# A change to a kernel

A Trainium2 kernel in Tile. Each change is traced through the code before it is run; then its result is given, and at the end why.

## The inputs

From the reference program:

~~~python
D_MODEL = 1024
BATCH = 1
SEQ = 1024
DEPTH = 1
MIX_WIDTH = D_MODEL
N_MIXERS = 4
GROUP_WIDTH = MIX_WIDTH // N_MIXERS
ATT_HEADS = 4
ATT_VDIM = GROUP_WIDTH // ATT_HEADS
ATT_QK = ATT_VDIM // 2
Q_BLOCK = 128
CONV_WIDTH = 31
CONV_GROUPS = 4
FNET_GROUPS = 4
SGU_CHUNK = 128
SGU_GROUPS = 4
D_FF = 4 * D_MODEL
EPS = 1e-6
A_COLS = 3 * GROUP_WIDTH
B_COLS = 2 * GROUP_WIDTH
C_COLS = GROUP_WIDTH
D_COLS = 2 * GROUP_WIDTH
IN_COLS = A_COLS + B_COLS + C_COLS + D_COLS
kernel_name = "hybrid_parallel_mixer_encoder"
_first_inputs = setup_inputs
_narrow_inputs = setup_inputs
~~~

The reference program's inputs, by name, type and shape:

~~~text
x: float32 [1, 1024, 1024]
norm1_g: float32 [1, 1024]
w_in: float32 [1, 1024, 2048]
lam_q1: float32 [1, 32]
lam_k1: float32 [1, 32]
lam_q2: float32 [1, 32]
lam_k2: float32 [1, 32]
subln_g: float32 [1, 64]
conv_dw_w: float32 [1, 31, 256]
conv_dw_b: float32 [1, 256]
conv_ln_g: float32 [1, 256]
conv_ln_b: float32 [1, 256]
conv_pw_w: float32 [1, 256, 256]
conv_pw_b: float32 [1, 256]
fnet_w: float32 [1, 4, 64, 64]
fnet_b: float32 [1, 256]
sgu_ln_g: float32 [1, 256]
sgu_ln_b: float32 [1, 256]
sgu_w: float32 [1, 4, 128, 128]
sgu_b: float32 [1, 4, 128]
w_out: float32 [1, 1024, 1024]
norm2_g: float32 [1, 1024]
w_up: float32 [1, 1024, 4096]
w_down: float32 [1, 4096, 1024]
final_g: float32 [1024]
~~~

## The kernel

This version passes the check below.

~~~python
import math
from contextlib import ExitStack
import numpy as np
import concourse.bass as bass
import concourse.tile as tile
from concourse import mybir
from concourse.masks import make_identity
F32 = mybir.dt.float32
F32R = mybir.dt.float32r
BF16 = mybir.dt.bfloat16
AF = mybir.ActivationFunctionType
ALU = mybir.AluOpType
AX = mybir.AxisListType
PSUM = bass.MemoryType.PSUM
DRAM = bass.MemoryType.DRAM
P = 128
S = 1024
D = 1024
NB = 8
HEADS = 4
TAPS = 31
PAD = 15
DFF = 4096
EPS = 1e-6
SCALE = 32 ** -0.5
LAM_INIT = 0.8 - 0.6 * math.exp(-0.3 * 0)
HALF = math.sqrt(0.5)
NVEC = 77
SL = 44
F15 = 3
G = 1
class Trunk:
    def __init__(self, ctx, tc, io):
        self.tc, self.nc, self.io = tc, tc.nc, io
        self.sb = ctx.enter_context(tc.tile_pool(name="sb", bufs=1))
        self.ps = ctx.enter_context(tc.tile_pool(name="ps", bufs=1, space=PSUM))
        self.dr = ctx.enter_context(tc.tile_pool(name="dr", bufs=1, space=DRAM))
        self.n = 0
        self.turn = 0
        self.wturn = 0
        self.pinned = False
        self.ticks = 0
        self.side = {}
        self.fillers = []
    def t(self, tag, shape, dt=F32, bufs=1):
        self.n += 1
        return self.sb.tile(shape, dt, tag=tag, name=f"{tag}_{self.n}", bufs=bufs)
    def big(self):
        self.n += 1
        return self.ps.tile([P, 1024], F32, tag="big", name=f"big_{self.n}", bufs=2)
    def sm(self, tag="sm"):
        self.n += 1
        return self.ps.tile([P, 512], F32, tag=tag, name=f"{tag}_{self.n}", bufs=3 if tag == "sm" else 1)
    def bank(self, tags):
        self.turn += 1
        return self.sm(tags[self.turn % len(tags)])
    def small(self, w, bufs=8):
        return self.t(f"c{w}", [P, w], F32, bufs=bufs)
    def at(self, tick, *fns):
        self.side.setdefault(tick, []).extend(fns)
    def tick(self):
        for f in self.side.pop(self.ticks, []):
            f()
        self.ticks += 1
    def fill(self, n=1):
        for _ in range(n):
            if self.fillers:
                self.fillers.pop(0)()
    def mm(self, *a, **k):
        self.tc.keep_in_program_order(self.nc.tensor.matmul(*a, **k))
    def tr(self, out, in_):
        self.tc.keep_in_program_order(self.nc.tensor.transpose(out, in_, self.ident))
    def split(self, src, hi, lo, eng=None):
        self.pin(self.nc.scalar.copy(hi, src))
        self.pin((eng or self.nc.vector).tensor_tensor(lo, src, hi.bitcast(F32), op=ALU.subtract))
    def pin(self, inst):
        if self.pinned:
            self.tc.keep_in_program_order(inst)
    def mm3(self, out, lh, ll, rh, rl, start, stop):
        self.mm(out, lh, rh, start=start, stop=False)
        self.mm(out, lh, rl, start=False, stop=False)
        self.mm(out, ll, rh, start=False, stop=stop)
    def power(self, out, in_, w):
        self.pin(self.nc.gpsimd.tensor_tensor(out, in_, self.mhalf[:, :w], op=ALU.pow))
    def rstd_of(self, ss, n, w=1):
        v = self.small(w)
        self.pin(self.nc.vector.tensor_scalar(v, ss, 1.0 / n, EPS, op0=ALU.mult, op1=ALU.add))
        r = self.small(w)
        self.power(r, v, w)
        return r
    def biased(self, src, b, hi, lo):
        self.nc.scalar.activation(hi, src, AF.Identity, bias=b)
        self.nc.vector.scalar_tensor_tensor(lo, src, b, hi.bitcast(F32), op0=ALU.add, op1=ALU.subtract)
    def wslots(self):
        self.wturn ^= 1
        return [f"W{4 * self.wturn + x}" for x in range(4)]
    def weights(self, dram, j):
        slots = self.wslots()
        w, todo = [], []
        for h in range(2):
            hi = self.t(slots[h], [P, 4, 256], F32R)
            lo = self.t(slots[2 + h], [P, 4, 256], F32R)
            st = self.t("stg", [P, 4, 256], F32, bufs=3)
            self.pin(self.nc.sync.dma_start(st, dram[j, :, 4 * h:4 * h + 4, :]))
            todo.append(lambda eng=self.nc.gpsimd, st=st, hi=hi, lo=lo: self.split(st, hi, lo, eng))
            w += [(hi[:, k, :], lo[:, k, :]) for k in range(4)]
        return w, todo
    def constants(self):
        nc, io = self.nc, self.io
        self.ident = self.t("ident", [P, P])
        make_identity(self.tc.nc, self.ident)
        self.mhalf = self.t("mhalf", [P, 32])
        nc.vector.memset(self.mhalf, -0.5)
        self.vec = self.t("vec", [P, NVEC])
        nc.sync.dma_start(self.vec, io["vec"])
        self.identb = self.t("identb", [P, P], BF16)
        nc.vector.tensor_copy(self.identb, self.ident)
        self.fold = self.t("fold", [P, 64])
        nc.vector.tensor_copy(self.fold[0:64], self.ident[0:64, 0:64])
        nc.vector.tensor_copy(self.fold[64:128], self.ident[64:128, 64:128])
        self.diag = self.t("diag", [P, HEADS, P], BF16)
        nc.gpsimd.dma_start(self.diag, io["diag"])
        v = self.vec
        self.dw_w = [v[:, 0:31], v[:, 31:62]]
        self.dw_b = [v[:, 62 + i:63 + i] for i in range(2)]
        self.ln_g = [v[:, 64 + i:65 + i] for i in range(2)]
        self.ln_b = [v[:, 66 + i:67 + i] for i in range(2)]
        self.pw_b = [v[:, 68 + i:69 + i] for i in range(2)]
        self.fn_b = [v[:, 70 + i:71 + i] for i in range(2)]
        self.subln = v[:, 72:73]
        self.sgu_b = [v[:, 73 + i:74 + i] for i in range(4)]
        self.qst = self.dr.tile([8, 112, S], F32, name="qst", tag="qst")
        self.kst = self.dr.tile([8, 112, S], F32, name="kst", tag="kst")
        self.vst = self.dr.tile([HEADS, P, NB, P], F32, name="vst", tag="vst")
    def bias_rows(self):
        keep = self.tc.keep_in_program_order
        for m in range(8):
            keep(self.nc.sync.dma_start(self.qst[m, 96:112, :], self.io["qbias"][m // 2]))
            keep(self.nc.sync.dma_start(self.kst[m, 96:112, :], self.io["kbias"]))
    def lam(self):
        nc, io = self.nc, self.io
        lv = self.t("lamv", [P, 4, 32])
        keep = self.tc.keep_in_program_order
        keep(nc.sync.dma_start(lv, io["lamv"].partition_broadcast(P)))
        keep(nc.vector.tensor_tensor(lv[:, 0:2, :], lv[:, 0:2, :], lv[:, 2:4, :], op=ALU.mult))
        d = self.small(2)
        nc.vector.tensor_reduce(d, lv[:, 0:2, :], axis=AX.X, op=ALU.add)
        e = self.small(2)
        nc.scalar.activation(e, d, AF.Exp)
        self.neglam = self.t("neglam", [P, 1])
        nc.vector.tensor_scalar(self.neglam, e[:, 1:2], -LAM_INIT, None, op0=ALU.add)
        nc.vector.tensor_tensor(self.neglam, self.neglam, e[:, 0:1], op=ALU.subtract)
    def norm(self, xt, xn, gain):
        nc = self.nc
        ss = self.small(1)
        self.pin(nc.scalar.activation(xn, xt, AF.Square, accum_out=ss))
        r = self.rstd_of(ss, D)
        self.pin(nc.vector.scalar_tensor_tensor(xn, xt, r, gain, op0=ALU.mult, op1=ALU.mult))
    def transposed(self, tags):
        return [[self.t(tags[2 * q + x], [P, 2, 512], F32R) for x in range(2)] for q in range(4)]
    def xb(self, x, k, tb):
        return self.xt[tb // 4][k // 2][x][:, k % 2, tb % 4 * P:tb % 4 * P + P]
    def transpose_in(self, xn, tb, qs, banks):
        pvs = [pt.rearrange("p (k t) -> p k t", k=2) for pt in banks]
        for q, pv in zip(qs, pvs):
            for i, x in enumerate(xn):
                for k in range(2):
                    c = 2 * q + k
                    self.tr(pv[:, k, i * P:(i + 1) * P], x[:, c * P:(c + 1) * P])
        ts = slice(tb % 4 * P, tb % 4 * P + 2 * P)
        for q, pv in zip(qs, pvs):
            hi, lo = self.xt[tb // 4][q]
            self.split(pv, hi[:, :, ts], lo[:, :, ts])
    def columns(self):
        w = self.ahead
        if self.groups:
            self.ahead, todo = self.weights(self.io["w_in"], self.groups.pop(0))
            for f in todo:
                f()
        return w
    def cols_transposed(self, w, j):
        out = self.big()
        cs = slice(j * P, j * P + P)
        for h in range(2):
            ts = slice(512 * h, 512 * h + 512)
            for k in range(8):
                hi, lo = self.xt[h][k // 2]
                self.mm3(out[:, ts], w[k][0][:, cs], w[k][1][:, cs], hi[:, k % 2, :], lo[:, k % 2, :], k == 0, k == 7)
                if k % 4 == 3:
                    self.tick()
        return out
    def cols_tokens(self, w, tb):
        out = self.sm()[:, 0:256]
        for k in range(8):
            self.mm3(out, self.xb(0, k, tb), self.xb(1, k, tb), w[k][0], w[k][1], k == 0, k == 7)
        return out
    def phase_x(self):
        nc, io = self.nc, self.io
        self.xt = [self.transposed([f"X{8 * h + x}" for x in range(8)]) for h in range(2)]
        xt = [self.t(f"T{tb}", [P, D]) for tb in range(NB)]
        xn = [self.t(f"T{8 + tb}", [P, D]) for tb in range(NB)]
        gain = self.t("gain", [P, D])
        self.pinned = True
        for tb in range(NB):
            self.pin(nc.sync.dma_start(xt[tb], io["x"][tb * P:(tb + 1) * P, :]))
            if tb == 1:
                self.pin(nc.sync.dma_start(gain, io["norm1_g"].partition_broadcast(P)))
                w, todo = self.weights(io["w_in"], self.groups.pop(0))
        for tb in (0, 1):
            self.norm(xt[tb], xn[tb], gain)
        todo[0]()
        for g in (0, 2, 4, 6):
            if g > 0:
                self.mixer_d_u(w, range(max(g - 3, 0), g - 1))
            if 0 < g < 6:
                for tb in (g + 2,):
                    self.norm(xt[tb], xn[tb], gain)
            pt = self.big()
            banks = [pt[:, :512], pt[:, 512:], self.sm("av"), self.sm()]
            self.transpose_in(xn[g:g + 2], g, range(4), banks)
            if g == 0:
                todo[1](nc.vector)
                self.norm(xt[2], xn[2], gain)
            if g < 6:
                self.norm(xt[g + 3], xn[g + 3], gain)
        self.mixer_d_u(w, (5,))
        self.ahead = None
        self.columns()
        self.pinned = False
        self.mixer_d_u(w, (6, 7))
    def mixer_d_u(self, w, tbs):
        if self.ticks == 0:
            self.u = [self.t(f"T{17 + h}", [P, 4, 256]) for h in range(2)]
        for tb in tbs:
            pt = self.cols_tokens(w, tb)
            self.pin(self.nc.scalar.copy(self.u[tb // 4][:, tb % 4, :], pt))
            self.tick()
    def mixer_d_v(self):
        nc, io = self.nc, self.io
        gb = self.t("stg", [P, 2, 256], F32, bufs=3)
        nc.sync.dma_start(gb, io["sgu_gb"].partition_broadcast(P))
        w = self.columns()
        self.vh = [self.t(("T19", "T20")[h], [P, 4, 256], F32R) for h in range(2)]
        self.vl = [self.t(f"T{16 - 16 * h}", [P, 4, 256], F32R) for h in range(2)]
        dv = [self.t(f"T{7 + h}", [P, 4, 256]) for h in range(2)]
        for tb in range(NB):
            h, i = divmod(tb, 4)
            pt = self.cols_tokens(w, tb)
            nc.scalar.copy(dv[h][:, i, :], pt)
            if i == 0:
                mv = self.t("c8", [P, 2, 4], F32, bufs=8)
            st6 = self.small(6)
            nc.vector.bn_stats(st6, dv[h][:, i, :])
            nc.vector.bn_aggr(mv[:, :, i], st6)
            if i == 3:
                var = self.small(4)
                nc.vector.tensor_scalar(var, mv[:, 1, :], EPS, None, op0=ALU.add)
                r = self.small(4)
                self.power(r, var, 4)
                for x in range(4):
                    vt = dv[h][:, x, :]
                    nc.vector.tensor_scalar(vt, vt, mv[:, 0, x:x + 1], r[:, x:x + 1], op0=ALU.subtract, op1=ALU.mult)
                for x, op in enumerate((ALU.mult, ALU.add)):
                    nc.gpsimd.tensor_tensor(dv[h], dv[h], gb[:, x, :].unsqueeze(1).broadcast_to([P, 4, 256]), op=op)
                self.split(dv[h], self.vh[h], self.vl[h])
            self.tick()
    def mixer_d_load(self):
        nc, io = self.nc, self.io
        self.sguw = self.t("T15", [P, 2, 4, P], F32R)
        st = self.t("stg", [P, 4, P], F32, bufs=3)
        nc.sync.dma_start(st, io["sgu_wT"])
        self.split(st, self.sguw[:, 0], self.sguw[:, 1])
    def mixer_d_gate(self, g):
        nc = self.nc
        pt = self.bank(("av", "sm"))
        ps = pt.rearrange("p (n c) -> p n c", n=8)
        gs = slice(64 * g, 64 * g + 64)
        for h in range(2):
            self.mm3(ps[:, 4 * h:4 * h + 4, :], self.sguw[:, 0, g, :], self.sguw[:, 1, g, :],
                     self.vh[h][:, :, gs], self.vl[h][:, :, gs], True, True)
        for h in range(2):
            ug = self.u[h][:, :, gs]
            nc.vector.scalar_tensor_tensor(ug, ps[:, 4 * h:4 * h + 4, :], self.sgu_b[g], ug, op0=ALU.add, op1=ALU.mult)
    def mixer_d_out(self, c, h):
        if c == h == 0:
            tags = ["T7", "T8", "T5", "T6"]
            self.yd = [[self.t(tags[2 * i + x], [P, S], F32R) for x in range(2)] for i in range(2)]
        pt = self.bank(("av", "sm"))
        for i in range(4):
            self.tr(pt[:, i * P:(i + 1) * P], self.u[h][:, i, c * P:(c + 1) * P])
        ts = slice(512 * h, 512 * h + 512)
        self.split(pt, self.yd[c][0][:, ts], self.yd[c][1][:, ts])
    def mixer_b_cols(self):
        nc = self.nc
        w = self.columns()
        sig = [self.t(f"T{13 + c}", [P, S]) for c in range(2)]
        for c in range(2):
            g = self.cols_transposed(w, c)
            nc.scalar.activation(sig[c], g, AF.Sigmoid)
        w = self.columns()
        self.z, self.acc = [], []
        for c in range(2):
            z = self.t(f"T{1 + c}", [P, S + 2 * PAD])
            nc.gpsimd.memset(z[:, 0:PAD], 0.0)
            nc.gpsimd.memset(z[:, PAD + S:], 0.0)
            a = self.cols_transposed(w, c)
            nc.vector.tensor_tensor(z[:, PAD:PAD + S], a, sig[c], op=ALU.mult)
            self.z.append(z)
    def conv_tap(self, c, j):
        nc, z = self.nc, self.z[c]
        if j == 0:
            self.acc.append(self.t(f"T{3 + c}", [P, S]))
            nc.vector.tensor_scalar(self.acc[c], z[:, 0:S], self.dw_w[c][:, 0:1], self.dw_b[c], op0=ALU.mult, op1=ALU.add)
        else:
            nc.vector.scalar_tensor_tensor(self.acc[c], z[:, j:j + S], self.dw_w[c][:, j:j + 1], self.acc[c],
                                           op0=ALU.mult, op1=ALU.add)
    def mixer_b_load(self):
        nc, io = self.nc, self.io
        self.pw = self.t("T1", [P, 2, 2, 256], F32R)
        st = self.t("stg", [P, 2, 256], F32, bufs=3)
        nc.sync.dma_start(st, io["conv_pw_w"])
        self.split(st, self.pw[:, 0], self.pw[:, 1])
    def mixer_b_norm(self, q):
        nc = self.nc
        if q == 0:
            self.xc = [self.t(("T0", "T16")[h], [P, 4, 256]) for h in range(2)]
            self.sq = self.t("T2", [P, 2, 2, 256])
        pt = self.sm("av")
        for i in range(2):
            for c in range(2):
                tb = 2 * q + i
                self.tr(pt[:, (2 * i + c) * P:(2 * i + c + 1) * P], self.acc[c][:, tb * P:(tb + 1) * P])
        pv = pt.rearrange("p (n c) -> p n c", c=64)
        mu = self.small(8)
        nc.vector.tensor_reduce(mu, pv, axis=AX.X, op=ALU.add)
        nc.vector.tensor_scalar(mu, mu, 1.0 / 64, None, op0=ALU.mult)
        x = self.xc[q // 2][:, 2 * (q % 2):2 * (q % 2) + 2, :].rearrange("p i (g c) -> p (i g) c", c=64)
        nc.vector.tensor_tensor(x, pv, mu.unsqueeze(2).broadcast_to([P, 8, 64]), op=ALU.subtract)
        s2 = self.sq[:, q % 2].rearrange("p i (g c) -> p (i g) c", c=64)
        nc.scalar.activation(s2, x, AF.Square)
        var = self.small(8)
        nc.vector.tensor_reduce(var, s2, axis=AX.X, op=ALU.add)
        rs = self.rstd_of(var, 64, 8)
        nc.vector.tensor_tensor(x, x, rs.unsqueeze(2).broadcast_to([P, 8, 64]), op=ALU.mult)
    def mixer_b_silu(self, c, h):
        nc = self.nc
        if c == h == 0:
            self.zh = [self.t(f"T{12 + i}", [P, S], F32R) for i in range(2)]
            self.zl = [self.t(f"T{3 + i}", [P, S], F32R) for i in range(2)]
        pt = self.bank(("av", "sm"))
        for i in range(4):
            self.tr(pt[:, i * P:(i + 1) * P], self.xc[h][:, i, c * P:(c + 1) * P])
        z2 = self.sq.rearrange("p a b c -> p (a b c)")[:, 512 * (c % 2):512 * (c % 2) + 512]
        nc.scalar.activation(z2, pt, AF.Silu, bias=self.ln_b[c], scale=self.ln_g[c])
        ts = slice(512 * h, 512 * h + 512)
        self.split(z2, self.zh[c][:, ts], self.zl[c][:, ts])
    def mixer_b_out(self, c, h):
        if c == h == 0:
            tags = ["T17", "T18", "T9", "T10"]
            self.yb = [[self.t(tags[2 * i + x], [P, S], F32R) for x in range(2)] for i in range(2)]
        pt = self.sm()
        ts = slice(512 * h, 512 * h + 512)
        cs = slice(c * P, c * P + P)
        for k in range(2):
            self.mm3(pt, self.pw[:, 0, k, cs], self.pw[:, 1, k, cs], self.zh[k][:, ts], self.zl[k][:, ts], k == 0, k == 1)
        self.biased(pt, self.pw_b[c], self.yb[c][0][:, ts], self.yb[c][1][:, ts])
    def qk_cols(self, which):
        nc = self.nc
        w = self.columns()
        dst = (self.qst, self.kst)[which]
        for j in range(2):
            ps = self.cols_transposed(w, j)
            hi = self.t("stg", [P, S], F32R, bufs=3)
            lo = self.t("stg", [P, S], F32R, bufs=3)
            if which == 0:
                nc.scalar.activation(hi, ps, AF.Copy, scale=SCALE)
                nc.vector.scalar_tensor_tensor(lo, ps, SCALE, hi.bitcast(F32), op0=ALU.mult, op1=ALU.subtract)
                rows = (hi, hi, lo)
            else:
                self.split(ps, hi, lo)
                rows = (hi, lo, hi)
            for m in range(4):
                for r in range(3):
                    nc.sync.dma_start(dst[4 * j + m, 32 * r:32 * r + 32, :], rows[r][32 * m:32 * m + 32, :].bitcast(F32))
    def v_cols(self):
        nc = self.nc
        w = self.columns()
        for tb in range(NB):
            pt = self.cols_tokens(w, tb)
            vv = self.t("avs", [P, HEADS, P], F32R, bufs=2)
            src = pt.rearrange("p (h c) -> p h c", h=HEADS)
            self.split(src, vv[:, :, 0:64], vv[:, :, 64:128])
            nc.sync.dma_start(self.vst[:, :, tb, :].rearrange("h p x -> p h x"), vv.bitcast(F32))
            self.tick()
    def mixer_c_cols(self):
        w = self.columns()
        tags = ["T9", "T10", "T11", "T12"]
        self.ct = [[self.t(tags[2 * c + x], [P, S], F32R) for x in range(2)] for c in range(2)]
        for c in range(2):
            ps = self.cols_transposed(w, c)
            self.split(ps, self.ct[c][0], self.ct[c][1])
    def mixer_c_load(self):
        nc, io = self.nc, self.io
        self.fc = self.t("T14", [P, 2, P], F32R)
        nc.gpsimd.dma_start(self.fc, io["dft_ch"])
        self.nyq = self.t("nyq", [P, 2], F32R)
        nc.gpsimd.dma_start(self.nyq, io["nyq"])
    def mixer_c_channels(self, q):
        if q == 0:
            self.x1 = [self.t(("T13", "T0")[h], [P, 4, 256]) for h in range(2)]
        pt = self.sm()
        for i in range(2):
            ts = slice((2 * q + i) * P, (2 * q + i + 1) * P)
            for c in range(2):
                self.mm3(pt[:, 256 * i + c * P:256 * i + (c + 1) * P], self.ct[c][0][:, ts], self.ct[c][1][:, ts],
                         self.fc[:, 0, :], self.fc[:, 1, :], True, True)
        self.nc.scalar.copy(self.x1[q // 2][:, 2 * (q % 2):2 * (q % 2) + 2, :], pt.rearrange("p (i c) -> p i c", i=2))
    def mixer_c_eight(self):
        nc, io = self.nc, self.io
        tt, stt = nc.vector.tensor_tensor, nc.vector.scalar_tensor_tensor
        x1 = self.x1
        sa = self.t("T9", [P, 4, 256])
        da = self.t("T10", [P, 4, 256])
        tt(sa, x1[0], x1[1], op=ALU.add)
        tt(da, x1[0], x1[1], op=ALU.subtract)
        em = self.t("T14", [P, 4, 256])
        c0 = self.t("T17", [P, 4, 256])
        c1 = self.t("T18", [P, 4, 256])
        tt(em[:, 0:2, :], sa[:, 0:2, :], sa[:, 2:4, :], op=ALU.add)
        tt(c0[:, 2:4, :], sa[:, 0:2, :], sa[:, 2:4, :], op=ALU.subtract)
        tt(c0[:, 0, :], em[:, 0, :], em[:, 1, :], op=ALU.add)
        tt(c0[:, 1, :], em[:, 0, :], em[:, 1, :], op=ALU.subtract)
        self.csh = [self.t(x, [P, 4, 256], F32R) for x in ("T11", "T12")]
        self.csl = [self.t(x, [P, 4, 256], F32R) for x in ("T13", "T0")]
        self.split(c0, self.csh[0], self.csl[0])
        tt(em[:, 2, :], da[:, 1, :], da[:, 3, :], op=ALU.subtract)
        tt(em[:, 3, :], da[:, 1, :], da[:, 3, :], op=ALU.add)
        stt(c1[:, 0, :], em[:, 2, :], HALF, da[:, 0, :], op0=ALU.mult, op1=ALU.add)
        stt(c1[:, 1, :], em[:, 2, :], -HALF, da[:, 0, :], op0=ALU.mult, op1=ALU.add)
        stt(c1[:, 2, :], em[:, 3, :], HALF, da[:, 2, :], op0=ALU.mult, op1=ALU.add)
        stt(c1[:, 3, :], em[:, 3, :], HALF, da[:, 2, :], op0=ALU.mult, op1=ALU.subtract)
        self.split(c1, self.csh[1], self.csl[1])
        self.tabs = []
        for i, tag in enumerate(("T15", "T16", "T19", "T20")):
            tb = self.t(tag, [P, 2, 8, 64], F32R)
            nc.gpsimd.dma_start(tb, io["dft_pos"][i])
            self.tabs.append(tb)
        fw = self.fw = self.t("T14", [P, 2, 2, 256], F32R)
        self.fwn = self.t("gain", [P, 2, 256], F32R)
        raw = self.t("stg", [P, 4, 256], F32, bufs=3)
        nc.sync.dma_start(raw[0:66], io["fnet_w4"])
        tt(raw[0:66, 0, :], raw[0:66, 0, :], raw[0:66, 1, :], op=ALU.add)
        tt(raw[0:62, 2, :], raw[0:62, 3, :], raw[0:62, 2, :], op=ALU.subtract)
        self.split(raw[0:66, 0, :], fw[0:66, 0, 0, :], fw[0:66, 0, 1, :])
        self.split(raw[0:62, 2, :], fw[0:62, 1, 0, :], fw[0:62, 1, 1, :])
        for x in range(2):
            nc.vector.tensor_scalar(self.fwn[0:62, x, :], fw[0:62, 1, x, :].bitcast(F32), -1.0, None, op0=ALU.mult)
        self.ah = self.t("T17", [66, 2, 514], F32R)
        self.al = self.t("T18", [66, 2, 514], F32R)
        self.bh = self.t("T9", [62, 2, 514], F32R)
        self.bl = self.t("T10", [62, 2, 514], F32R)
        for b in (self.bh, self.bl):
            nc.vector.memset(b.bitcast(F32)[:, :, 512:514], 0.0)
    def mixer_c_positions(self, pr, which):
        cosr = {0: (0, 0), 4: (0, 1), 2: (0, 2), 1: (1, 0), 3: (1, 1)}
        sinr = {2: (0, 3), 1: (1, 2), 3: (1, 3)}
        n0, n = ((0, 66), (66, 62))[which]
        cs = slice(pr * P + n0, pr * P + n0 + n)
        pv = self.sm().rearrange("p (r k) -> p r k", r=8)[0:n]
        tc, ts = self.tabs[2 * which], self.tabs[2 * which + 1]
        def stat(ref):
            i, j = ref
            return self.csh[i][:, j, cs], self.csl[i][:, j, cs]
        for r in (0, 4):
            self.mm3(pv[:, r, :], *stat(cosr[r]), tc[:, 0, r, :], tc[:, 1, r, :], True, True)
        for r in (2, 1, 3):
            rr = slice(r, 9 - r, 8 - 2 * r)
            self.mm3(pv[:, rr, :], *stat(cosr[r]), tc[:, 0, rr, :], tc[:, 1, rr, :], True, False)
            self.mm3(pv[:, rr, :], *stat(sinr[r]), ts[:, 0, rr, :], ts[:, 1, rr, :], False, True)
        hi, lo = ((self.ah, self.al), (self.bh, self.bl))[which]
        self.split(pv.rearrange("p r k -> p k r"), hi[:, pr, 0:512].rearrange("p (k r) -> p k r", r=8),
                   lo[:, pr, 0:512].rearrange("p (k r) -> p k r", r=8))
        if which == 0:
            pn = self.sm("av")[0:n, 0:2]
            lh, ll = stat(cosr[0])
            self.mm(pn, lh, self.nyq, start=True, stop=False)
            self.mm(pn, ll, self.nyq, start=False, stop=True)
            self.split(pn, hi[:, pr, 512:514], lo[:, pr, 512:514])
    def mixer_c_out(self, pr, half):
        if pr == half == 0:
            tags = ["T15", "T11", "T19", "T20"]
            self.yc = [[self.t(tags[2 * c + x], [P, S], F32R) for x in range(2)] for c in range(2)]
        fw = self.fw
        ws = slice(pr * P, pr * P + P)
        ks = slice(half, half + 512)
        pt = self.sm()
        self.mm3(pt, fw[0:66, 0, 0, ws], fw[0:66, 0, 1, ws], self.ah[:, pr, ks], self.al[:, pr, ks], True, False)
        m = fw[:, 1] if half == 0 else self.fwn
        self.mm3(pt, m[0:62, 0, ws], m[0:62, 1, ws], self.bh[:, pr, ks], self.bl[:, pr, ks], False, True)
        os = slice(0, 512) if half == 0 else slice(1023, 511, -1)
        self.biased(pt, self.fn_b[pr], self.yc[pr][0][:, os], self.yc[pr][1][:, os])
    def load_k(self, h, tags):
        self.ks[h] = []
        for m in range(2):
            kt = self.t(tags[m], [112, S], F32R, bufs=3 if tags[m] == "stg" else 1)
            self.nc.sync.dma_start(kt.bitcast(F32), self.kst[2 * h + m])
            self.ks[h].append(kt)
    def load_v(self, h):
        v = self.t(f"X{4 + h % 2}", [P, NB, P], F32R)
        self.nc.sync.dma_start(v.bitcast(F32), self.vst[h])
        self.vs[h] = v
    def load_q(self, h, half, tag):
        self.qt[h] = self.t(tag, [112, 2, 512], F32R, bufs=3 if tag == "stg" else 1)
        self.nc.sync.dma_start(self.qt[h].bitcast(F32), self.qst[2 * h:2 * h + 2, :, 512 * half:512 * half + 512].rearrange("m r t -> r m t"))
    def scores(self, n, step):
        nc = self.nc
        h, pr = 2 * (n // 8) + n % 2, n % 8 // 2
        i, m = divmod(step, 2)
        if step == 0:
            if n == 0:
                self.load_k(0, ("stg", "stg"))
                self.load_q(0, 0, "stg")
            else:
                if n == 2 or pr == 0:
                    self.load_k(h, (f"X{2 * (h % 2)}", f"X{2 * (h % 2) + 1}"))
                if n == 2 or pr % 2 == 0:
                    self.load_q(h, pr // 2, f"X{6 + h % 2}")
                if pr == 0:
                    self.load_v(h)
            self.st[n] = dict(h=h, pr=pr, sums=[None, None], rec=[None, None], w=[[None, None], [None, None]])
        st = self.st[n]
        qb = 2 * pr + i
        if m == 0:
            st["sums"][i] = self.small(2)
        sc = self.big()
        q = self.qt[h][:, m, (qb % 4) * P:(qb % 4 + 1) * P]
        for kh in range(2):
            own = qb - 4 * kh
            if not 0 <= own < 4:
                parts = [(0, 4)]
            else:
                parts = [x for x in ((0, own), (own, own + 1), (own + 1, 4)) if x[0] < x[1]]
            for x, y in parts:
                cs = slice(512 * kh + P * x, 512 * kh + P * y)
                dg = x == own and y == own + 1
                self.mm(sc[:, cs], q, self.ks[h][m][:, cs], start=True, stop=not dg)
                if dg:
                    self.mm(sc[:, cs], self.identb, self.diag[:, h, :], start=False, stop=True)
        nm = self.small(1)
        nc.vector.tensor_reduce(nm, sc, axis=AX.X, op=ALU.max, negate=True)
        if m == 0:
            tag = self.p1.pop(0)
            self.p1.append(tag)
        else:
            tag = f"W{4 + i}"
        p = self.t(tag, [P, S])
        nc.scalar.activation(p, sc, AF.Exp, bias=nm, accum_out=st["sums"][i][:, m:m + 1])
        st["w"][i][m] = p
        if m == 1:
            self.combine(n, i)
    def combine(self, n, i):
        nc = self.nc
        st = self.st[n]
        sums = st["sums"][i]
        rec = st["rec"][i] = self.small(2)
        nc.vector.reciprocal(rec, sums)
        cc = self.small(1)
        nc.vector.scalar_tensor_tensor(cc, sums[:, 0:1], self.neglam, rec[:, 1:2], op0=ALU.mult, op1=ALU.mult)
        p1, p2 = st["w"][i]
        if i == 1:
            nc.vector.scalar_tensor_tensor(p1, p2, cc, p1, op0=ALU.mult, op1=ALU.add)
        else:
            nc.gpsimd.tensor_scalar(p2, p2, cc, 0.0, op0=ALU.mult, op1=ALU.add)
            nc.gpsimd.tensor_tensor(p1, p1, p2, op=ALU.add)
    def turned(self, n, kp):
        st = self.st[n]
        pv = self.sm().rearrange("p (k q) -> p k q", k=2)
        for i in range(2):
            for kk in range(2):
                kb = 2 * kp + kk
                self.tr(pv[:, kk, i * P:(i + 1) * P], st["w"][i][0][:, kb * P:(kb + 1) * P])
        wt = self.t(("X12", "X13")[kp % 2], [P, 2, 2, 256], F32R)
        self.split(pv, wt[:, 0], wt[:, 1])
        st["wt"] = st.get("wt", []) + [wt]
    def apply(self, n, kp):
        st = self.st[n]
        if kp == 0:
            st["av"] = self.sm("av")
        av, v, wt = st["av"], self.vs[st["h"]], st["wt"][kp]
        for kk in range(2):
            kb = 2 * kp + kk
            if kb > 0:
                self.mm(av[0:64, 0:256], v[:, kb, 0:64], wt[:, 1, kk, :], start=False, stop=False)
            self.mm(av[:, 0:256], v[:, kb, :], wt[:, 0, kk, :], start=kb == 0, stop=kb == 7)
            if kb == 0:
                self.mm(av[0:64, 0:256], v[:, kb, 0:64], wt[:, 1, kk, :], start=False, stop=False)
        if kp == 3:
            st["avs"] = self.t("avs", [P, 256], F32, bufs=2)
            self.nc.scalar.copy(st["avs"], av[:, 0:256])
    def heads_out(self, n):
        nc = self.nc
        st = self.st[n]
        po = self.sm()
        for i in range(2):
            self.mm(po[:, 64 * i:64 * i + 64], st["avs"][:, i * P:(i + 1) * P], self.fold, start=True, stop=True)
        ss = self.small(2)
        oo = self.t("oo", [P, P], F32, bufs=2)
        nc.scalar.copy(oo, po[:, 0:P])
        junk = self.t("junk", [P, P], F32)
        for i in range(2):
            nc.scalar.activation(junk[:, 64 * i:64 * i + 64], oo[:, 64 * i:64 * i + 64], AF.Square,
                                 scale=st["rec"][i][:, 0:1], accum_out=ss[:, i:i + 1])
        st["oo"], st["r"] = oo, self.rstd_of(ss, 64, 2)
    def heads_scaled(self, n):
        st = self.st.pop(n)
        h, pr = st["h"], st["pr"]
        for i in range(2):
            qb = 2 * pr + i
            self.nc.vector.tensor_scalar(self.ya[qb // 4][:, qb % 4, 64 * h:64 * h + 64], st["oo"][:, 64 * i:64 * i + 64],
                                         st["rec"][i][:, 0:1], st["r"][:, i:i + 1], op0=ALU.mult, op1=ALU.mult)
    def attention(self):
        N = 4 * HEADS
        ahead = 6
        a = {pr: self.w_out_a(pr) for pr in range(4)}
        for n in range(N):
            for kp in range(4):
                m, step = divmod(4 * n + kp + ahead, 4)
                if m < N:
                    self.scores(m, step)
                self.turned(n, kp)
                if n > 0:
                    if kp == 1:
                        self.heads_out(n - 1)
                    if kp == 3:
                        self.heads_scaled(n - 1)
                x = 4 * n + kp
                if x < SL:
                    self.fill(64 * (x + 1) // SL - 64 * x // SL)
                elif n < 15:
                    self.fill(1)
                else:
                    self.fill(F15)
                if n == 14 and kp == 2:
                    for f in range(3):
                        self.up_weights(f)
                if kp > 0:
                    self.apply(n, kp - 1)
            self.apply(n, 3)
            if n == 10:
                self.fillers += a[0][:5] + [lambda: None] * G + a[0][5:]
            if n == 12:
                self.fillers += a[1][:5] + [lambda: None] * G + a[1][5:]
            if n == 14:
                b = self.up_parts(0, 0)
                self.fillers += a[2][:1] + b[:1] + a[2][1:5] + b[1:] + a[2][5:]
        self.tail = a[3]
    def attended(self, pr):
        nc, ya = self.nc, self.ya
        pv = self.sm().rearrange("p (c q) -> p c q", c=2)
        for c in range(2):
            for i in range(2):
                qb = 2 * pr + i
                self.tr(pv[:, c, i * P:(i + 1) * P], ya[qb // 4][:, qb % 4, c * P:(c + 1) * P])
        yt = self.yt[pr] = self.t("stg", [P, 2, 2, 256], F32R, bufs=3)
        nc.scalar.activation(yt[:, 0], pv, AF.Copy, scale=self.subln_s)
        nc.vector.scalar_tensor_tensor(yt[:, 1], pv, self.subln_s, yt[:, 0].bitcast(F32), op0=ALU.mult, op1=ALU.subtract)
    def w_out_bcd(self):
        nc, io = self.nc, self.io
        tags = ["T0", "T1", "T2", "T3", "T4", "T12", "T13", "T16"]
        self.x2 = [None] * NB
        ys = self.yb + self.yc + self.yd
        box = {}
        def load(j):
            for x in range(3):
                w = self.t(self.wring[(3 * j + x) % 6], [P, 2, 2, 256], F32R)
                st = self.t("stg", [P, 2, 256], F32, bufs=3)
                nc.sync.dma_start(st, io["w_out"][j, :, 2 + 2 * x:4 + 2 * x, :])
                self.split(st, w[:, 0], w[:, 1], nc.gpsimd)
                box[j] = box.get(j, []) + [(w[:, 0, k, :], w[:, 1, k, :]) for k in range(2)]
        def part(j, tb, half):
            ts = slice(tb * P, tb * P + P)
            if half == 0:
                if tb == 0:
                    load(j + 1) if j < 3 else self.w_out_a_weights()
                if j == 0:
                    self.x2[tb] = self.t(tags[tb], [P, D])
                    nc.sync.dma_start(self.x2[tb], io["x"][tb * P:(tb + 1) * P, :])
                box["pt"] = self.sm()
            pt, w = box["pt"], box[j]
            for k in range(3 * half, 3 * half + 3):
                self.mm3(pt[:, :256], ys[k][0][:, ts], ys[k][1][:, ts], w[k][0], w[k][1], k == 0, k == 5)
            if half == 1:
                xs = self.x2[tb][:, 256 * j:256 * j + 256]
                nc.vector.tensor_tensor(xs, pt[:, :256], xs, op=ALU.add)
        load(0)
        return [lambda j=j, tb=tb, half=half: part(j, tb, half) for j in range(4) for tb in range(NB) for half in range(2)]
    def w_out_a_weights(self):
        nc, io = self.nc, self.io
        self.wa = []
        for k in range(2):
            hi = self.t(self.wring[2 * k], [P, D], F32R)
            lo = self.t(self.wring[2 * k + 1], [P, D], F32R)
            st = self.t("stg", [P, D], F32, bufs=3)
            nc.sync.dma_start(st.rearrange("p (j c) -> p j c", j=4), io["w_out"][:, :, k, :].rearrange("j p c -> p j c"))
            self.split(st, hi, lo, nc.gpsimd)
            self.wa.append((hi, lo))
        self.p1.remove("gain")
        self.gain = self.t("gain", [P, D])
        nc.sync.dma_start(self.gain, io["norm2_g"].partition_broadcast(P))
    def w_out_a(self, pr):
        nc = self.nc
        xn = []
        def rows(i, j):
            yt, wa = self.yt[pr], self.wa
            tb = 2 * pr + i
            ts = slice(i * P, i * P + P)
            pt = self.sm()
            cs = slice(512 * j, 512 * j + 512)
            for k in range(2):
                self.mm3(pt, yt[:, 0, k, ts], yt[:, 1, k, ts], wa[k][0][:, cs], wa[k][1][:, cs], k == 0, k == 1)
            nc.vector.tensor_tensor(self.x2[tb][:, cs], pt, self.x2[tb][:, cs], op=ALU.add)
            if j == 1:
                xn.append(self.t("stg", [P, D], F32, bufs=3))
                self.norm(self.x2[tb], xn[i], self.gain)
        def turn(q):
            if pr % 2 == 0 and q == 0:
                tags = (("T5", "T6", "T7", "T8", "T9", "T10", "T11", "T15"),
                        ("T17", "T18", "T19", "T20", "X0", "X1", "X4", "X6"))[pr // 2]
                self.xt[pr // 2] = self.transposed(tags)
            self.transpose_in(xn, 2 * pr, [q], [self.sm() if pr < 3 else self.bank(("sm", "av"))])
        return [lambda: self.attended(pr)] + [lambda i=i, j=j: rows(i, j) for i in range(2) for j in range(2)] + [
            lambda q=q: turn(q) for q in range(4)]
    def up_weights(self, f):
        i = f % 2
        tags = ("X2", "X3") if f == 2 else (f"W{4 + 2 * i}", f"W{5 + 2 * i}")
        wu = [self.t(tag, [P, 8, P], F32R) for tag in tags]
        st = self.t("stg", [P, 8, P], F32, bufs=3)
        self.nc.sync.dma_start(st, self.io["w_up"][f])
        self.split(st, wu[0], wu[1])
        self.wu[f] = wu
    def down_weights(self, f):
        i = f % 2
        wd = [self.t(f"W{2 * i + x}", [P, D], F32R) for x in range(2)]
        st = self.t("stg", [P, D], F32, bufs=3)
        self.nc.sync.dma_start(st, self.io["w_down"][f])
        self.split(st, wd[0], wd[1])
        self.wd[f] = wd
    def up(self, f, h, parts=range(4)):
        nc = self.nc
        if h == 0 and 0 in parts:
            if f == 2:
                self.ups[f] = [self.sm(), self.sm()]
            else:
                up = self.big()
                self.ups[f] = [up[:, 0:512], up[:, 512:1024], up]
        up, wu = self.ups[f], self.wu[f]
        for q in parts:
            hi, lo = self.xt[h][q]
            for k in (2 * q, 2 * q + 1):
                self.mm3(up[h], wu[0][:, k, :], wu[1][:, k, :], hi[:, k % 2, :], lo[:, k % 2, :], k == 0, k == 7)
        if h == 1:
            r = self.t(("X13", "X14")[f % 2], [P, S])
            if f == 2:
                for i in range(2):
                    nc.scalar.activation(r[:, 512 * i:512 * i + 512], up[i], AF.Relu)
            else:
                nc.scalar.activation(r, up[2], AF.Relu)
            nc.vector.tensor_tensor(r, r, r, op=ALU.mult)
            gh = self.t(f"X{7 + f % 3}", [P, S], F32R)
            gl = self.t(f"X{10 + f % 3}", [P, S], F32R)
            self.split(r, gh, gl)
            self.gs[f] = gh, gl
    def down(self, f, tb):
        ts = slice(tb * P, tb * P + P)
        for j in range(2):
            cs = slice(512 * j, 512 * j + 512)
            pt = self.bank(("sm", "sm", "sm", "av"))
            for i in range(2):
                g, d = self.gs[f + i], self.wd[f + i]
                self.mm3(pt, g[0][:, ts], g[1][:, ts], d[0][:, cs], d[1][:, cs], i == 0, i == 1)
            self.nc.vector.tensor_tensor(self.x2[tb][:, cs], pt, self.x2[tb][:, cs], op=ALU.add)
    def up_parts(self, f, h):
        return [lambda q=q: self.up(f, h, (q,)) for q in range(4)]
    def merged(self, a, b):
        out = []
        for i, x in enumerate(a):
            out += [x] + b[i * len(b) // len(a):(i + 1) * len(b) // len(a)]
        return out + (b if not a else [])
    def mlp(self):
        last = DFF // P - 2
        self.heads_out(15)
        self.heads_scaled(15)
        self.fill(len(self.fillers))
        a, b = self.tail, self.up_parts(1, 0) + self.up_parts(2, 0)
        for f in b[:2] + a[:1] + b[2:3] + a[1:3] + b[3:4] + a[3:5] + b[4:8] + a[5:]:
            f()
        self.up(0, 1)
        self.up(1, 1)
        for f in range(0, last + 2, 2):
            for i in range(2):
                self.down_weights(f + i)
                if f < last and f + i > 0:
                    self.up_weights(f + 2 + i)
            if f == 0:
                self.up(2, 1)
            elif f < last:
                self.up(f + 2, 0)
            for tb in range(NB):
                self.down(f, tb)
                if f == last:
                    self.final(tb)
            if f < last:
                if f > 0:
                    self.up(f + 2, 1)
                self.up(f + 3, 0)
                self.up(f + 3, 1)
    def final(self, tb):
        nc, io = self.nc, self.io
        if tb == 0:
            self.gain = self.t("gain", [P, D])
            nc.sync.dma_start(self.gain, io["final_g"].partition_broadcast(P))
        o = self.t(("X2", "X3")[tb % 2], [P, D])
        self.norm(self.x2[tb], o, self.gain)
        nc.sync.dma_start(io["out"][tb * P:(tb + 1) * P, :], o)
    def run(self):
        self.constants()
        self.groups = [6, 4, 3, 7, 5, 0, 1, 2]
        for x in range(2 * TAPS):
            self.at(20 + 4 * x // 7, lambda x=x: self.conv_tap(x // TAPS, x % TAPS))
        self.at(26, self.mixer_d_load, self.mixer_c_load, self.bias_rows, self.lam)
        for g in range(4):
            self.at(39 + g, lambda g=g: self.mixer_d_gate(g))
        for x in range(4):
            self.at(43 + x, lambda x=x: self.mixer_d_out(x // 2, x % 2))
        for q in range(4):
            self.at(43 + q, lambda q=q: self.mixer_c_channels(q))
        self.at(46, self.mixer_c_eight)
        for x in range(4):
            self.at(52 + x, lambda x=x: self.mixer_c_positions(x // 2, x % 2))
        self.at(50, self.mixer_b_load)
        for x in range(4):
            self.at(56 + x, lambda x=x: self.mixer_c_out(x // 2, x % 2))
        for q in range(4):
            self.at(56 + q, lambda q=q: self.mixer_b_norm(q))
        for x in range(4):
            self.at(60 + x, lambda x=x: self.mixer_b_silu(x % 2, x // 2))
        for x in range(2):
            self.at(62 + x, lambda x=x: self.scores(0, x))
        self.phase_x()
        self.mixer_b_cols()
        self.mixer_d_v()
        self.mixer_c_cols()
        self.qk_cols(0)
        self.qk_cols(1)
        self.st, self.vs, self.ks, self.qt, self.yt = {}, {}, {}, {}, {}
        self.p1 = ["T14", "gain", "X8", "X9", "X10", "X11"]
        self.subln_s = self.t("sublns", [P, 1])
        self.nc.vector.tensor_scalar(self.subln_s, self.subln, 1.0 - LAM_INIT, None, op0=ALU.mult)
        self.v_cols()
        assert not self.side
        self.wring = ["W0", "W1", "W2", "W3", "W6", "W7"]
        self.load_v(0)
        self.ya = [self.t(("X14", "X15")[i], [P, 4, 256]) for i in range(2)]
        for x in range(4):
            self.scores(*divmod(2 + x, 4))
            self.mixer_b_out(x // 2, x % 2)
        self.fillers += self.w_out_bcd()
        self.wu, self.wd, self.ups, self.gs = {}, {}, {}, {}
        self.attention()
        self.mlp()
def _f32r(a):
    b = np.ascontiguousarray(a, np.float32).view(np.uint32).astype(np.uint64)
    b = (b + 0x7FF + ((b >> 12) & 1)) & 0xFFFFF000
    return b.astype(np.uint32).view(np.float32)
def _pair(a):
    hi = _f32r(a.astype(np.float32))
    lo = _f32r((a - hi.astype(np.float64)).astype(np.float32))
    return hi, lo
def _constants():
    c = {}
    ch = np.arange(64)[:, None]
    cos = np.cos(2 * np.pi * ch * np.arange(33) / 64)
    sin = np.sin(2 * np.pi * ch * np.arange(1, 32) / 64)
    m = np.zeros((128, 128))
    for g in range(2):
        m[64 * g:64 * g + 64, 33 * g:33 * g + 33] = cos
        m[64 * g:64 * g + 64, 66 + 31 * g:97 + 31 * g] = sin
    c["dft_ch"] = np.stack(_pair(m), 1)
    b = np.arange(128)[:, None, None]
    r = np.arange(8)[None, :, None]
    k = 8 * np.arange(64)[None, None, :] + r
    ang = 2 * np.pi * ((b * k) % 1024) / 1024
    sg = np.where(r > 4, 1.0, -1.0)
    tabs = [np.cos(ang), sg * np.sin(ang), np.sin(ang), -sg * np.cos(ang)]
    c["dft_pos"] = np.stack([np.stack(_pair(t / 256), 1) for t in tabs])
    c["nyq"] = np.repeat(((-1.0) ** np.arange(128) / 256)[:, None], 2, 1).astype(np.float32)
    slopes = [2.0 ** (-8.0 * (i + 1) / HEADS) for i in range(HEADS)]
    pos = np.arange(S)
    ind = (pos[None, :] // P == np.arange(NB)[:, None]).astype(np.float64)
    sign = np.sign(pos[None, :] // P - np.arange(NB)[:, None])
    c["kbias"] = np.concatenate([ind, ind * pos], 0).astype(np.float32)
    c["qbias"] = np.stack([np.concatenate([-s * sign * pos, s * sign], 0) for s in slopes]).astype(np.float32)
    d = np.abs(np.arange(P)[:, None] - np.arange(P)[None, :])
    c["diag"] = np.stack([-s * d for s in slopes], 1).astype(np.float32)
    return c
def _layouts(a):
    o = {}
    f = lambda n: np.asarray(a[n])
    o["x"] = f("x")[0]
    for n in ("norm1_g", "norm2_g"):
        o[n] = f(n)[0]
    o["final_g"] = f("final_g")
    for n in ("w_in", "w_out"):
        w = f(n)[0]
        o[n] = w.reshape(8, P, w.shape[1] // 256, 256).transpose(2, 1, 0, 3)
    o["w_up"] = f("w_up")[0].reshape(8, P, DFF // P, P).transpose(2, 1, 0, 3)
    o["w_down"] = f("w_down")[0].reshape(DFF // P, P, D)
    o["lamv"] = np.stack([f(n)[0] for n in ("lam_q1", "lam_q2", "lam_k1", "lam_k2")])
    o["sgu_gb"] = np.stack([f("sgu_ln_g")[0], f("sgu_ln_b")[0]])
    o["sgu_wT"] = f("sgu_w")[0].transpose(2, 0, 1)
    o["conv_pw_w"] = f("conv_pw_w")[0].reshape(2, P, 256).transpose(1, 0, 2)
    two = lambda n: f(n)[0].reshape(2, P).T
    dw = f("conv_dw_w")[0].reshape(TAPS, 2, P).transpose(2, 1, 0).reshape(P, 2 * TAPS)
    sub = np.tile(f("subln_g")[0], 2)[:, None]
    o["vec"] = np.concatenate([dw, two("conv_dw_b"), two("conv_ln_g"), two("conv_ln_b"), two("conv_pw_b"),
                               two("fnet_b"), sub, f("sgu_b")[0].T], 1)
    w = f("fnet_w")[0]
    w4 = np.zeros((66, 4, 2, 128), w.dtype)
    for pr in range(2):
        for g in range(2):
            e = slice(64 * g, 64 * g + 64)
            wg = w[2 * pr + g]
            w4[33 * g:33 * g + 33, 0, pr, e] = wg[0:33]
            w4[33 * g + 1:33 * g + 32, 1, pr, e] = wg[63:32:-1]
            w4[31 * g:31 * g + 31, 2, pr, e] = wg[1:32]
            w4[31 * g:31 * g + 31, 3, pr, e] = wg[63:32:-1]
    o["fnet_w4"] = w4.reshape(66, 4, 256)
    return {n: np.ascontiguousarray(v) for n, v in o.items()}
def kernel(**inputs):
    import concourse.bacc as bacc
    from concourse.bass_utils import run_bass_kernel_spmd
    nc = bacc.Bacc("TRN2", target_bir_lowering=False, num_devices=1)
    arrays, io = {}, {}
    for name, a in {**_layouts(inputs), **_constants()}.items():
        a = np.ascontiguousarray(a)
        arrays[f"in_{name}_dram"] = a
        io[name] = nc.dram_tensor(f"in_{name}_dram", a.shape, mybir.dt.from_np(a.dtype), kind="ExternalInput").ap()
    io["out"] = nc.dram_tensor("out_0_dram", (S, D), F32, kind="ExternalOutput").ap()
    with tile.TileContext(nc, schedule_with_timeline_sim=True) as tc, ExitStack() as ctx:
        Trunk(ctx, tc, io).run()
    r = run_bass_kernel_spmd(nc, [arrays], core_ids=[0])
    return r.results[0]["out_0_dram"].reshape(1, S, D)
~~~

## The check

Each version is built for the chip and then run in the instruction-level simulator with its race detector on. The run must end, and the outputs must be finite and agree with the reference within bounds. A version can fail by a data race, a semaphore race, a deadlock, NaN or inf, wrong values, a read of memory that it has not written, or a refusal by the build. The simulator fills memory that was never written with NaN and refuses most reads of bytes that still belong to an earlier tile. Tile gives a tile its slot at its first write; tiles of one tag take their slots in the order in which the code first writes them, while other ready work may be reordered; a deadlock over slots is found when the kernel is built.

## Change 1, to the kernel above

~~~diff
--- before.py
+++ after.py
@@ -739,7 +739,7 @@
         self.split(st, wu[0], wu[1])
         self.wu[f] = wu
     def down_weights(self, f):
-        i = f % 2
+        i = f % 2 + 2 * (f > self.last)
         wd = [self.t(f"W{2 * i + x}", [P, D], F32R) for x in range(2)]
         st = self.t("stg", [P, D], F32, bufs=3)
         self.nc.sync.dma_start(st, self.io["w_down"][f])
@@ -766,18 +766,19 @@
             else:
                 nc.scalar.activation(r, up[2], AF.Relu)
             nc.vector.tensor_tensor(r, r, r, op=ALU.mult)
-            gh = self.t(f"X{7 + f % 3}", [P, S], F32R)
-            gl = self.t(f"X{10 + f % 3}", [P, S], F32R)
+            end = f > self.last + 2
+            gh = self.t("X2" if end else f"X{7 + f % 3}", [P, S], F32R)
+            gl = self.t("X3" if end else f"X{10 + f % 3}", [P, S], F32R)
             self.split(r, gh, gl)
             self.gs[f] = gh, gl
-    def down(self, f, tb):
+    def down(self, fs, tb):
         ts = slice(tb * P, tb * P + P)
         for j in range(2):
             cs = slice(512 * j, 512 * j + 512)
             pt = self.bank(("sm", "sm", "sm", "av"))
-            for i in range(2):
-                g, d = self.gs[f + i], self.wd[f + i]
-                self.mm3(pt, g[0][:, ts], g[1][:, ts], d[0][:, cs], d[1][:, cs], i == 0, i == 1)
+            for f in fs:
+                g, d = self.gs[f], self.wd[f]
+                self.mm3(pt, g[0][:, ts], g[1][:, ts], d[0][:, cs], d[1][:, cs], f == fs[0], f == fs[-1])
             self.nc.vector.tensor_tensor(self.x2[tb][:, cs], pt, self.x2[tb][:, cs], op=ALU.add)
     def up_parts(self, f, h):
         return [lambda q=q: self.up(f, h, (q,)) for q in range(4)]
@@ -787,7 +788,7 @@
             out += [x] + b[i * len(b) // len(a):(i + 1) * len(b) // len(a)]
         return out + (b if not a else [])
     def mlp(self):
-        last = DFF // P - 2
+        last = self.last
         self.heads_out(15)
         self.heads_scaled(15)
         self.fill(len(self.fillers))
@@ -796,30 +797,37 @@
             f()
         self.up(0, 1)
         self.up(1, 1)
-        for f in range(0, last + 2, 2):
+        for f in range(0, last, 2):
             for i in range(2):
                 self.down_weights(f + i)
-                if f < last and f + i > 0:
+                if f + i > 0:
                     self.up_weights(f + 2 + i)
             if f == 0:
                 self.up(2, 1)
-            elif f < last:
+            else:
                 self.up(f + 2, 0)
             for tb in range(NB):
-                self.down(f, tb)
-                if f == last:
-                    self.final(tb)
-            if f < last:
-                if f > 0:
-                    self.up(f + 2, 1)
-                self.up(f + 3, 0)
-                self.up(f + 3, 1)
+                self.down((f, f + 1), tb)
+            if f > 0:
+                self.up(f + 2, 1)
+            self.up(f + 3, 0)
+            self.up(f + 3, 1)
+        for i in range(2):
+            self.down_weights(last - 1 + i)
+            self.up_weights(last + 1 + i)
+        for i in range(2):
+            self.up(last + 1 + i, 0)
+            self.up(last + 1 + i, 1)
+            self.down_weights(last + 1 + i)
+        for tb in range(NB):
+            self.down(range(last - 1, last + 3), tb)
+            self.final(tb)
     def final(self, tb):
         nc, io = self.nc, self.io
         if tb == 0:
             self.gain = self.t("gain", [P, D])
             nc.sync.dma_start(self.gain, io["final_g"].partition_broadcast(P))
-        o = self.t(("X2", "X3")[tb % 2], [P, D])
+        o = self.t(("T5", "T6", "T7", "T8", "T9", "T10", "T11", "T15")[tb], [P, D])
         self.norm(self.x2[tb], o, self.gain)
         nc.sync.dma_start(io["out"][tb * P:(tb + 1) * P, :], o)
     def run(self):
@@ -866,6 +874,7 @@
             self.mixer_b_out(x // 2, x % 2)
         self.fillers += self.w_out_bcd()
         self.wu, self.wd, self.ups, self.gs = {}, {}, {}, {}
+        self.last = DFF // P - 3
         self.attention()
         self.mlp()
 def _f32r(a):
~~~

### Trace

1. The hunks, in order.
 - `down_weights`: slot index becomes `f % 2 + 2 * (f > self.last)`; tags W0..W7.
 - `up`: `end = f > self.last + 2` selects X2/X3 for `gh`/`gl`, otherwise X7..X9 and X10..X12.
 - `down`: takes a sequence `fs`; one PSUM bank accumulates over all of `fs`; tags sm and av.
 - `mlp`: `last = self.last`; loop is `range(0, last, 2)`; a closing section loads, runs `up`, and accumulates `range(last - 1, last + 3)`.
 - `final`: `o` goes to eight tags T5..T11 and T15, one per tb.
 - `run`: `self.last = DFF // P - 3`.

2. Constants. DFF // P = 4096 // 128 = 32, so `self.last` = 29. It is set before `self.attention()`. `down_weights` and `up` with h == 1 are first called in `mlp`, so the name exists before its first read.

3. `down_weights` slots. For f = 0..29 the condition `f > 29` is false, so i is 0 or 1 and the tags are W0..W3, as before. For f = 30 the index is 2, tags W4 and W5; for f = 31 it is 3, tags W6 and W7. `up_weights(30)` also uses W4/W5 and `up_weights(31)` uses W6/W7. In the closing section `self.up(last + 1 + i, 1)` comes before `self.down_weights(last + 1 + i)`, so the last reads of wu[30] are traced before wd[30] is first written. Those slots turn over cleanly.

4. `down` with a sequence. For `(f, f + 1)`, `f == fs[0]` gives start on the first and `f == fs[-1]` gives stop on the second, as before. For `range(28, 32)`, fs[0] = 28 and fs[-1] = 31. A range can be indexed this way. `mm3` starts only on its first product and stops only on its third, so twelve matmuls form one group in one 512-column bank. The group itself is legal; its data is examined below.

5. Loop trips. `range(0, 29, 2)` is 0, 2, ..., 26, 28: fifteen trips.
 - f = 0: `down_weights(0)`, `down_weights(1)`, `up_weights(3)`; `up(2, 1)`; `down((0, 1), tb)`; `up(3, 0)`, `up(3, 1)`. This matches the old first trip.
 - f = 14: down weights 14 and 15, up weights 16 and 17, `up(16, 0)`, down 14 and 15, `up(16, 1)`, `up(17, ...)`. This matches too.
 - f = 26: up 28 and 29 are produced, down 26 and 27 are added.
 - f = 28: down weights 28 and 29, up weights 30 and 31, `up(30, 0)`, `down((28, 29), tb)` into x2, `up(30, 1)`, `up(31, 0)`, `up(31, 1)`.
 After the loop the section handles `last - 1 + i` = 28 and 29, `last + 1 + i` = 30 and 31, and then `self.down(range(last - 1, last + 3), tb)` = 28, 29, 30, 31. Question: are blocks 28 and 29 added twice? Yes. Nothing removes trip 28 from the loop, and both calls add into `self.x2[tb]`. The values would be wrong if the run got that far.

6. Slots of the gs tiles, hi/lo, by f % 3.
 - f = 28: 28 % 3 = 1, tags X8/X11.
 - f = 29: 2, tags X9/X12.
 - f = 30: 0, tags X7/X10.
 - f = 31: 1, tags X8/X11, unless `end` holds.
 `end` is `f > self.last + 2`, which is 31 > 31, false. No f reaches 32, so X2/X3 are never chosen. Block 31 therefore shares X8/X11 with block 28, each tag having `bufs=1`.

7. Does block 28 still have readers when block 31 is written? In trip f = 28, `up(31, 1)` allocates a first gs[31] in X8/X11. The closing section runs `up(30, ...)` and `up(31, ...)` again, allocating a second gs[30] in X7/X10 and a second gs[31] in X8/X11. `self.gs[28]` is not reassigned: the last `up(28, 1)` was in trip 26. So `g, d = self.gs[f], self.wd[f]` at f = 28 in the final `down` reads the old X8/X11 tile, for all eight tb.

8. What the slot rules make of this. A tile's release depends on all its accessors, and the final `down` matmuls are accessors of gs[28]. The first gs[31] has its first write at `self.split(r, gh, gl)` in trip 28, and it needs the slot that gs[28] holds. So that split waits for the last final `down` matmul on gs[28], at tb = 7. The second gs[31] uses the same tags and is first written after the first one, so it waits as well.

9. Can the final `down` matmuls run without it? `mm` wraps each matmul in `keep_in_program_order`. The tb = 7 read of gs[28] follows the tb = 0 group, whose last block is f = 31 and reads the second gs[31]. The cycle is: first gs[31] waits for release of gs[28]; release waits for the tb = 7 matmul; that matmul is behind the tb = 0 matmul on the second gs[31]; the second gs[31] waits for the first gs[31] to be placed and released. Reordering elsewhere cannot break it, because each link is a data, slot or fixed PE order.

10. Even without the repeated `up(31)`, would it close? Yes: a single gs[31] in X8 would wait for gs[28], whose tb = 7 reader is behind the tb = 0 reader of gs[31]. The slot clash is enough on its own.

11. Remaining places. Tags W0..W3 at the second `down_weights(28)` and `(29)` follow the trip 28 readers, since `self.wd[f]` is replaced. The repeated `up_weights(30)` and `(31)` also replace their dictionary entries. For `final`, T5..T11 and T15 hold xt[0], whose last readers are the `up(31, 0)` matmuls, traced before `final`; each `o` is [P, D] fp32, 4 KiB, the size of a [P, 2, 512] tile. The `gain` tag is reused after its norm2 readers. None of these is a fault.

12. Weighing. Two faults follow from the printed lines: blocks 28 and 29 summed twice (wrong values, only after a complete run), and gs[31] taking X8/X11 from a gs[28] still to be read. The second makes a cycle over slots on every schedule and is met when the kernel is built, before any value exists. Nothing reads stale bytes first, since the slot is withheld rather than overwritten. The expected outcome is a deadlock reported while scheduling.

Verdict before the run: it deadlocks (chance of passing: 2 in 100).

### Result

The version deadlocked.

~~~text
DeadlockException: Deadlock detected!
Tile X8_1590_9338 (needed by I-9340, InstTensorCopy from kernel.py::74) is waiting for a slot of tag 'X8' of pool 'sb' (bufs=1); all of that tag's slots are held by X8_1550_9018.
Tile X14_1612_9477 (needed by I-9478, InstActivation from kernel.py::767) is waiting for a slot of tag 'X14' of pool 'sb' (bufs=1); all of that tag's slots are held by X14_1589_9335.
If the tiles on a line above must be live at the same time, raise bufs= for their tag or give some of them another tag.
  line 958, in kernel: with tile.TileContext(nc, schedule_with_timeline_sim=True) as tc, ExitStack() as ctx:
~~~

## Trying a fix

Step 8 found this fault: X8_1590 is the first gs[31] high tile, X8_1550 is gs[28], and I-9340 is the copy in split. X14_1589 is that block's r and X14_1612 the r of the repeat in step 5, whose loop bound also needs mending.

~~~diff
--- before.py
+++ after.py
@@ -767,5 +767,5 @@
                 nc.scalar.activation(r, up[2], AF.Relu)
             nc.vector.tensor_tensor(r, r, r, op=ALU.mult)
-            end = f > self.last + 2
+            end = f > self.last + 1
             gh = self.t("X2" if end else f"X{7 + f % 3}", [P, S], F32R)
             gl = self.t("X3" if end else f"X{10 + f % 3}", [P, S], F32R)
@@ -798,5 +798,5 @@
         self.up(0, 1)
         self.up(1, 1)
-        for f in range(0, last, 2):
+        for f in range(0, last - 1, 2):
             for i in range(2):
                 self.down_weights(f + i)
~~~

Block 31 moves to X2/X3, free since up(2, 1), so blocks 28 to 31 hold four distinct tag pairs. The loop stops after trip 26, leaving each block added once. wd[30] and wd[31] follow the last reads of W4 to W7, and the outputs follow those of xt[0]. No tag grows. The remaining risk is an unseen ordering fault in the closing section; none shows in the traced slot turnover. Chance of passing: 93 in 100.

The patched version passed the check.

The run confirms that the two edits together build and agree with the reference; neither edit was run alone, and the patched version was not run on a chip. The patch cures the fault for the check: block 31 no longer needs the tags of block 28, and each block is added once. It adds no ordering and keeps the four-block accumulation. Renumbering `self.last` with all its uses would be another place to mend.

## Why change 1 failed

The deciding rule is in the check's text: a tile gets its slot at its first write, and tiles of one tag are first written in code order. With one slot per tag, a tile that is read until the end cannot make way for one that an earlier matmul of the kept order reads. Before the change, `down` summed blocks 28 and 29 before `up(31, 1)` wrote X8, so three pairs of tags in rotation were enough.

On a chip. The build stops while the instructions are being ordered, so no program exists and nothing reaches a chip.

The trace in hindsight. The decisive steps are 6 to 9, which hold: the `end` test, the shared tags and the kept PE order. Step 10 sees that the clash needs no repeated block. The second fault of step 5, blocks 28 and 29 summed twice, is right from the code, but the failing build ended before any value existed. The patched version lacks it, as its loop ends at 26. No step rested on a left-out line.

To carry over. When an accumulation is lengthened so that more blocks stay live to the end, recompute the shared loop bound, list which blocks the slots of each tag must hold during the last groups, and check that every special-case test is true for the block it is meant for.
